# A change to a kernel

A Trainium2 kernel in raw Bass for eight cores. Each change is traced through the code before it is run; then its result is given, and at the end why.

## The inputs

From the reference program:

~~~python
D_MODEL = 1024
BATCH = 8
SEQ = 2048
DEPTH = 1
DEC_BATCH = 128
DEC_SEQ = 1
MIX_WIDTH = 2 * D_MODEL
CONV_CH = MIX_WIDTH // 2
CONV_GROUPS = 16
SHORT_CONV_W = 3
SSM_CH = MIX_WIDTH - CONV_CH
SSM_HEAD_DIM = 64
SSM_HEADS = SSM_CH // SSM_HEAD_DIM
SSM_GROUPS = 2
SSM_STATE = 128
SSM_CONV_W = 4
SSM_CHUNK = 128
XBC_CH = SSM_CH + 2 * SSM_GROUPS * SSM_STATE
IN_COLS = 3 * CONV_CH + SSM_CH + XBC_CH + SSM_HEADS
D_FF = 4 * D_MODEL
ALPHA = (2 * DEPTH) ** 0.25
BETA = (8 * DEPTH) ** -0.25
LN_EPS = 1e-5
RMS_EPS = 1e-5
def setup_inputs(seed: int = 0) -> dict:
    key = jax.random.key(seed)
    ks = jax.random.split(key, 32)
    f32 = jnp.float32
    nrm = lambda k, shape, s: jax.random.normal(k, shape, f32) * s
    dt0 = jnp.exp(jax.random.uniform(ks[20], (DEPTH, SSM_HEADS), f32, np.log(1e-3), np.log(1e-1)))
    return {
        'x_prompt': nrm(ks[0], (BATCH, SEQ, D_MODEL), 1.0),
        'x_sample': nrm(ks[1], (DEC_BATCH, DEC_SEQ, D_MODEL), 1.0),
        'state_conv': nrm(ks[2], (DEPTH, DEC_BATCH, SHORT_CONV_W - 1, CONV_CH), 1.0),
        'state_ssm_conv': nrm(ks[3], (DEPTH, DEC_BATCH, SSM_CONV_W - 1, XBC_CH), 1.0),
        'state_ssm': nrm(ks[4], (DEPTH, DEC_BATCH, SSM_HEADS, SSM_HEAD_DIM, SSM_STATE), 0.1),
        'c_prompt': nrm(ks[5], (BATCH, D_MODEL), 1.0),
        'c_sample': nrm(ks[6], (DEC_BATCH, D_MODEL), 1.0),
        'w_ada': nrm(ks[7], (DEPTH, D_MODEL, 6 * D_MODEL), 0.1 * D_MODEL ** -0.5),
        'b_ada': nrm(ks[8], (DEPTH, 6 * D_MODEL), 0.01),
        'w_in': nrm(ks[9], (DEPTH, D_MODEL, IN_COLS), D_MODEL ** -0.5),
        'conv_w': nrm(ks[10], (DEPTH, SHORT_CONV_W, CONV_CH), SHORT_CONV_W ** -0.5),
        'conv_norm_w': 1.0 + nrm(ks[11], (DEPTH, CONV_CH), 0.02),
        'ssm_conv_w': nrm(ks[12], (DEPTH, SSM_CONV_W, XBC_CH), SSM_CONV_W ** -0.5),
        'ssm_conv_b': nrm(ks[13], (DEPTH, XBC_CH), 0.01),
        'dt_bias': dt0 + jnp.log(-jnp.expm1(-dt0)),
        'a_log': jnp.log(jax.random.uniform(ks[14], (DEPTH, SSM_HEADS), f32, 1.0, 16.0)),
        'd_skip': 1.0 + nrm(ks[15], (DEPTH, SSM_HEADS), 0.02),
        'ssm_norm_w': 1.0 + nrm(ks[16], (DEPTH, SSM_CH), 0.02),
        'w_out': nrm(ks[17], (DEPTH, MIX_WIDTH, D_MODEL), BETA * MIX_WIDTH ** -0.5),
        'ln1_g': 1.0 + nrm(ks[18], (DEPTH, D_MODEL), 0.02),
        'ln1_b': nrm(ks[19], (DEPTH, D_MODEL), 0.01),
        'w_up': nrm(ks[21], (DEPTH, D_MODEL, D_FF), D_MODEL ** -0.5),
        'w_down': nrm(ks[22], (DEPTH, D_FF, D_MODEL), BETA * D_FF ** -0.5),
        'ln2_g': 1.0 + nrm(ks[23], (DEPTH, D_MODEL), 0.02),
        'ln2_b': nrm(ks[24], (DEPTH, D_MODEL), 0.01),
    }
~~~

## The kernel

This version passes the check below. Parts that the changes do not touch are left out, as marked.

~~~python
import numpy as np
from contextlib import ExitStack
import concourse.bass as bass
import concourse.mybir as mybir
from concourse.bass_utils import run_bass_kernel_spmd
F32 = mybir.dt.float32
BF16 = mybir.dt.bfloat16
AF = mybir.ActivationFunctionType
ALU = mybir.AluOpType
AX = mybir.AxisListType
T = 2048
NS = 16
NTOK = T + NS
# ... lines 14 to 16 left out
NSLOT = 5
TILES = [(0, 512), (512, 512), (1024, 512), (1536, 512), (2048, 16)]
ORDER1 = [(0, 512), (512, 512), (1024, 512), (2048, 16), (1536, 512)]
ORDER2 = [(2048, 16), (0, 512), (512, 512), (1024, 512), (1536, 256), (1792, 256)]
V_BADA, V_CW, V_CNW, V_SCW, V_SCB = 0, 48, 72, 80, 128
V_L1G, V_L1B, V_L2G, V_L2B = 140, 148, 156, 164
V_DCH, V_ALCH, V_DTBCH, V_SNWCH = 172, 180, 188, 196
V_ALB, V_DTB, V_DSB = 204, 220, 236
NV = 252
C_ID, C_MLE, C_MGT, C_BONES, C_ONES, C_SEL = 0, 128, 256, 384, 512, 640
NC_ = 656
MASKED = -1e30
def bc(ap, shape):
    return ap.broadcast_to(shape)
def mm(pe, out, pairs):
    last = None
    for i, (l, m) in enumerate(pairs):
        last = pe.matmul(out, lhsT=l, rhs=m, start=(i == 0), stop=(i == len(pairs) - 1))
    return last
def heads(ap):
    return ap.rearrange("p (h x) -> p h x", x=64)
def build_program():
    nc = bass.Bass("TRN2", target_bir_lowering=False)
    din = lambda n, sh: nc.dram_tensor(n, sh, F32, kind="ExternalInput").ap()
    dout = lambda n, sh: nc.dram_tensor(n, sh, F32, kind="ExternalOutput").ap()
    xT_d = din("xT", [4, 128, 4096])
    xsT_d = din("xsT", [1024, NS])
    cT_d = din("cT", [1024, 17])
# ... lines 45 to 51 stand in the diff
    yT_d = dout("yT", [4, 128, 4096])
    ysT_d = dout("ysT", [1024, NS])
    ncp_d = dout("ncp", [128, 16])
    nscp_d = dout("nscp", [128, 36])
    nsp_d = dout("nsp", [128, 1024])
    ncs_d = dout("ncs", [128, 8 * NS * 2])
    nscs_d = dout("nscs", [128, 12 * NS * 3])
    nss_d = dout("nss", [NS, 128, 1024])
    with ExitStack() as es:
        sem = lambda n: es.enter_context(nc.semaphore(n))
        sb = lambda n, sh, dt=F32: es.enter_context(nc.sbuf_tensor("s_" + n, sh, dt))
        R1 = sb("R1", [128, 16 * NTOK], BF16)
# ... lines 64 to 66 left out
        vecs = sb("vecs", [128, NV])
        cst = sb("cst", [128, NC_])
        mod = sb("mod", [128, 48, 17])
        cTf = sb("cTf", [128, 8, 17])
        cTb = sb("cTb", [128, 8, 17], BF16)
        xs = sb("xs", [128, 8, NS])
        identb = sb("identb", [128, 128], BF16)
        bonesb = sb("bonesb", [128, 128], BF16)
        onesb = sb("onesb", [128, 128], BF16)
        DI = sb("DI", [128, 8, 128], BF16)
        maskb = sb("maskb", [128, 4, 128], BF16)
        dtb = sb("dtb", [128, 5, 256])
        zsS = sb("zsS", [128, 8, NS])
        aneg = sb("aneg", [128, 16])
        anegch = sb("anegch", [128, 8])
        wdt = sb("wdt", [128, 8, 16], BF16)
# ... lines 83 to 85 left out
        nscp_sb = sb("nscp_sb", [128, 12, 3])
        stc = sb("stc", [128, 8, NS, 2])
        stsc = sb("stsc", [128, 12, NS, 3])
        ncs_sb = sb("ncs_sb", [128, 8, NS, 2])
        nscs_sb = sb("nscs_sb", [128, 12, NS, 3])
# ... lines 91 to 98 stand in the diff
        R1f = R1.bitcast(F32)
        Ub32 = U.bitcast(F32)
        r2f = lambda off, n: R2[:, off:off + n]
        r2b = lambda off, n: R2b[:, 2 * off:2 * off + n]
        ident = cst[:, C_ID:C_ID + 128]
        mle = cst[:, C_MLE:C_MLE + 128]
        mgt = cst[:, C_MGT:C_MGT + 128]
        ones = cst[:, C_ONES:C_ONES + 128]
        blocks = []
# ... lines 108 to 122 stand in the diff
        for cb, h in ((1, 1), (2, 0), (2, 1), (3, 0), (3, 1)):
            B_OUT[cb, h] = addblk(D_OUT + 2 * cb + h)
        B_UP, B_DN = [], []
        for q in range(4):
            B_UP.append([addblk(D_MLP + 8 * q + i) for i in range(4)])
            B_DN.append([addblk(D_MLP + 8 * q + 4 + i) for i in range(4)])
        late_before = [8 + sum(LATE_ADA[:n]) for n in range(7)]
        late_end = [8] + [B_XBC[n + 1] for n in range(5)]
        d_vecs, d_cst, d_cT, d_xs, d_stc, d_stsc, d_wdt = (sem("d_" + n) for n in ("vecs", "cst", "cT", "xs", "stc", "stsc", "wdt"))
        d_w = [sem(f"d_w{i}") for i in range(NSLOT)]
        d_xin = [sem(f"d_xin{i}") for i in range(4)]
        d_st = [sem(f"d_st{i}") for i in range(4)]
        d_nss = [sem(f"d_nss{i}") for i in range(4)]
        d_out = sem("d_out")
        d_wo = [sem(f"d_wo{i}") for i in range(3)]
# ... lines 138 to 145 stand in the diff
        a_xt, a_btok, a_E, a_L, a_sbf, a_th, a_sq, a_rs = (sem(n) for n in ("a_xt", "a_btok", "a_E", "a_L", "a_sbf", "a_th", "a_sq", "a_rs"))
        v_xd, v_m, v_sadd, v_z, v_gate, v_fin, v_s0 = (sem(n) for n in ("v_xd", "v_m", "v_sadd", "v_z", "v_gate", "v_fin", "v_s0"))
        l_xw, l_ce, l_dec = sem("l_xw"), sem("l_ce"), sem("l_dec")
        sm_dve, sm_act, p_sT, v_rj, p_bcj, l_sd, v_st, p_zs, zs_ok, p_sn = (sem(n) for n in ("sm_dve", "sm_act", "p_sT", "v_rj", "p_bcj", "l_sd", "v_st", "p_zs", "zs_ok", "p_sn"))
        p_g, p_h, p_b, p_q, a_gcs, a_cB, a_sqc, a_rsc, v_pf, v_cA, v_gb, v_ymc, v_cz, l_ncp, l_ncs = (
            sem(n) for n in ("p_g", "p_h", "p_b", "p_q", "a_gcs", "a_cB", "a_sqc", "a_rsc", "v_pf", "v_cA", "v_gb", "v_ymc", "v_cz", "l_ncp", "l_ncs"))
        mm_o, v_xs, v_dns = (sem(n) for n in ("mm_o", "v_xs", "v_dns"))
        LN = [dict((n, sem(f"{n}{j}")) for n in ("v_x", "a_lsq", "p_mean", "p_msq", "v_stat", "a_rstd", "v_ln", "l_ln", "a_ln", "v_sv")) for j in range(2)]
        mm_up, a_rl, v_h, mm_dn, v_res = sem("mm_up"), sem("a_rl"), sem("v_h"), sem("mm_dn"), sem("v_res")
# ... lines 155 to 162 stand in the diff
        Btok = [R1[:, 5120 + i * 256:5376 + i * 256] for i in range(2)]
        A3 = R1[:, 5632:6400].rearrange("p (c x) -> p c x", x=48)
        acs3 = R1[0:48, 6400:8448]
        sqp = R1[:, 8448:10496].rearrange("p (k t) -> p k t", t=256)
        Lq = [R1f[:, 5248 + i * 512:5760 + i * 512].rearrange("p (h s) -> p h s", s=128) for i in range(2)]
        Eq = [R1f[:, 6272 + i * 512:6784 + i * 512].rearrange("p (h s) -> p h s", s=128) for i in range(2)]
        th = R1f[:, 7296:7808].rearrange("p (k t) -> p k t", t=256)
        zs = [r2f(4096 + i * 2048, 2048).rearrange("p (k t) -> p k t", t=256) for i in range(2)]
        sel = r2b(8192, 2048)[0:48, :].rearrange("p (h s) -> p h s", s=128)
        nsel = r2b(9216, 2048)[0:48, :].rearrange("p (h s) -> p h s", s=128)
        Mh = [r2b(10240 + i * 1024, 2048).rearrange("p (h s) -> p h s", s=128) for i in range(2)]
        CE = [r2b(12288 + i * 1024, 2048).rearrange("p (h s) -> p h s", s=128) for i in range(2)]
# ... lines 175 to 181 stand in the diff
        sqs = r2b(1024, 128).rearrange("p (k j) -> p k j", j=NS)
        BCtok = r2f(1088, 512)
        rhsj = [r2f(1600 + i * 512, 512) for i in range(2)]
        T1s = r2f(2624, 1024)
        Stb = [r2f(3648 + i * 1024, 1024).rearrange("p (k n) -> p k n", n=128) for i in range(4)]
        pful = [r2f(i * 2052, 2050) for i in range(2)]
        gcs = [r2f(4104 + i * 512, 512) for i in range(2)]
        cA = [r2f(5128 + i * 512, 512) for i in range(3)]
        cB = [r2f(6664 + i * 512, 512) for i in range(2)]
        gbcv = [r2f(7688 + i * 512, 512) for i in range(3)]
        sqb = [r2b(9224 + i * 256, 512) for i in range(3)]
        rsq = [r2f(9992 + i * 512, 512) for i in range(2)]
# ... lines 194 to 204 left out
        Vv = R1[:, 0:8 * NTOK].rearrange("p (k t) -> p k t", t=NTOK)
        HQ = R1[:, 8 * NTOK:16 * NTOK].rearrange("p (k t) -> p k t", t=NTOK)
        ysTr = ysT_d.rearrange("(k p) t -> p k t", p=128)
        iters = [(kb, cc, i) for kb in range(4) for cc in range(2) for i in range(5)]
        NI = len(iters)
        taps_before = [sum(2 if i < 4 else 3 for (_, _, i) in iters[:s]) for s in range(NI + 1)]
        full_before = [sum(1 for (_, _, i) in iters[:s] if i < 4) for s in range(NI + 1)]
        used_up = {}
# ... lines 213 to 221 stand in the diff
            for b, s in zip(B_CONV[kb], (p_g, p_h, p_b)):
                used_up[b] = (s, 10 * (kb + 1))
        for (cb, h), b in B_OUT.items():
            used_up[b] = (mm_o, 32 + 2 * (cb + 1))
        for q in range(4):
            for n in range(4):
                used_up[B_UP[q][n]] = (mm_up, 40 * q + 10 * (n + 1))
                used_up[B_DN[q][n]] = (mm_dn, 40 * q + 10 * (n + 1))
# ... lines 230 to 241 left out
        loaded = lambda b: (d_w[b % NSLOT], 16 * (b // NSLOT + 1))
        wslot = lambda b: ring[b % NSLOT]
        col = lambda b, kk, cc: wslot(b)[:, kk, cc * 128:(cc + 1) * 128]
        def load_blocks(pool, b0, b1):
            for b in range(b0, b1):
                if b >= NSLOT:
                    pool.wait_ge(*used_up[b - NSLOT])
                pool.dma_start(out=wslot(b)[:, :, :], in_=blocks[b]).then_inc(d_w[b % NSLOT], 16)
        def pe_program(pe):
            def modulation(blk0, blk1):
                for c in range(2 * blk0, 2 * blk1):
# ... lines 253 to 259 stand in the diff
            modulation(0, 8)
            for kx in range(12):
# ... lines 262 to 311 stand in the diff
                for j in range(4):
                    last = pe.matmul(pb[2][:, j * 128:(j + 1) * 128], lhsT=sel[:, 4 * q + j, :], rhs=acs3[:, c * 128:(c + 1) * 128], start=True, stop=True)
                last.then_inc(p_row, 1)
            def segs(c, q):
                if 4 * c + q >= 1:
                    pe.wait_ge(a_L, 4 * c + q)
                pe.matmul(pb[3][:, :], lhsT=identb[:], rhs=maskb[:], start=True, stop=False)
                pe.matmul(pb[3][:, :], lhsT=acs3[:, c * 128:(c + 1) * 128], rhs=nsel[:, 4 * q:4 * q + 4, :], start=False, stop=False)
                for j in range(4):
                    last = pe.matmul(pb[3][:, j * 128:(j + 1) * 128], lhsT=sel[:, 4 * q + j, :], rhs=acs3[:, c * 128:(c + 1) * 128], start=False, stop=(j == 3))
                last.then_inc(p_seg, 1)
            def gate_proj(c, u):
# ... lines 324 to 330 left out
                for cc in range(2):
                    last = mm(pe, pb[7][:, cc * 256:(cc + 1) * 256], [(col(B_Z[ku], kk, cc), Uv[:, kk, (c // 2) * 256:(c // 2 + 1) * 256]) for kk in range(8)])
# ... lines 333 to 338 left out
            def out_heads(m, g):
# ... lines 340 to 344 left out
                for kx in range(4 * g, 4 * g + 4):
                    cs = slice((kx % 4) * 128, (kx % 4 + 1) * 128)
                    pe.matmul(pb[4 + g][:, cs], lhsT=DI[:, kx, :], rhs=ymix[:, 8 + kx, m * 128:(m + 1) * 128], start=True, stop=False)
                    for h2 in range(2):
                        h = 2 * kx + h2
                        hs, ps = slice(h * 64, (h + 1) * 64), slice(h2 * 64, (h2 + 1) * 64)
                        pe.matmul(pb[4 + g][ps, cs], lhsT=xdt[m % 2][:, hs], rhs=Mh[m % 2][:, h, :], start=False, stop=False)
                        last = pe.matmul(pb[4 + g][ps, cs], lhsT=Sbf[:, hs], rhs=CE[m % 2][:, h, :], start=False, stop=True)
                last.then_inc(p_y, 1)
            for c in range(18):
                m = c - 1
                if c < 16:
# ... lines 357 to 359 left out
                    for kx in range(8):
                        last = pe.transpose(out=pbb[0][:, kx * 128:(kx + 1) * 128], in_=ymix[:, 8 + kx, ts_], identity=identb[:])
# ... lines 362 to 364 left out
                    for g in range(2):
                        last = pe.transpose(out=pbb[1][:, 512 + g * 128:512 + (g + 1) * 128], in_=BCT[:, g, ts_], identity=identb[:])
# ... lines 367 to 369 left out
                    for g in range(2):
                        last = pe.matmul(pb[1][:, g * 128:(g + 1) * 128], lhsT=BCT[:, g, ts_], rhs=BCT[:, 2 + g, ts_], start=True, stop=True)
# ... lines 372 to 381 left out
                if c >= 3 and c % 2 == 1:
# ... lines 383 to 386 left out
                    for g in range(2):
                        last = mm(pe, pb[7][:, g * 256:(g + 1) * 256], [(onesb[:], sqp[:, 4 * g + kk, :]) for kk in range(4)])
# ... lines 389 to 393 left out
                if c == 16:
                    pe.wait_ge(v_z, 32)
                    for k in range(8):
                        last = mm(pe, pb[7][:, k * 16:(k + 1) * 16], [(col(B_Z[k // 2], kk, k % 2), Uv[:, kk, T:NTOK]) for kk in range(8)])
                    last.then_inc(p_zs, 1)
                if 1 <= c <= 16:
                    state(m, 1)
                    out_heads(m, 1)
# ... lines 402 to 408 stand in the diff
            last.then_inc(p_sT, 1)
            for j in range(NS):
                pe.wait_ge(v_rj, j + 1)
                if j >= 7:
                    pe.wait_ge(v_st, 4 * (j - 7) + 3)
                mm(pe, pb[1 + j % 7][:, :], [(ones[0:16, :], rhsj[j % 2][0:16, :])]).then_inc(p_bcj, 1)
            pe.wait_ge(sm_act, 7)
            pe.wait_ge(v_st, 4 * NS)
            for g in range(2):
                last = mm(pe, pb[1][:, g * 16:(g + 1) * 16], [(onesb[:], sqs[:, 4 * g + kk, :]) for kk in range(4)])
            last.then_inc(p_sn, 1)
# ... lines 420 to 501 left out
        def act_program(act):
            A = lambda out, in_, func=AF.Copy, **kw: act.activation(out=out, in_=in_, func=func, **kw)
            act.wait_ge(d_cT, 16)
            A(cTb[:], cTf[:]).then_inc(c_act, 1)
            act.wait_ge(d_cst, 16)
            A(identb[:], ident).then_inc(c_act, 1)
            A(bonesb[:], cst[:, C_BONES:C_BONES + 128]).then_inc(c_act, 1)
            A(onesb[:], ones).then_inc(c_act, 1)
            act.wait_ge(d_vecs, 16)
            A(aneg[:], vecs[:, V_ALB:V_ALB + 16], AF.Exp).then_inc(c_act, 1)
            A(anegch[:], vecs[:, V_ALCH:V_ALCH + 8], AF.Exp).then_inc(c_act, 1)
            act.wait_ge(modv, 2)
            for i in range(4):
# ... lines 515 to 564 stand in the diff
                if Q >= 2:
                    act.wait_ge(l_ce, Q - 1)
                A(Eq[q % 2], pb[2][:, :].rearrange("p (h s) -> p h s", s=128), AF.Exp).then_inc(a_E, 1)
            def exp_segs(c, q):
# ... lines 569 to 572 left out
                A(Lq[q % 2], pb[3][:, :].rearrange("p (h s) -> p h s", s=128), AF.Exp).then_inc(a_L, 1)
# ... lines 574 to 719 left out
            def ln2_out(p, kk):
                t0, n = ORDER2[p]
                act.wait_ge(LN[1]["l_ln"], 8 * p + kk + 1)
                A(X1(kk, t0, n), lt1[(8 * p + kk) % 4][:, 0:n], AF.Identity, scale=vecs[:, V_L2G + kk:V_L2G + kk + 1],
                  bias=vecs[:, V_L2B + kk:V_L2B + kk + 1]).then_inc(LN[1]["a_ln"], 1)
# ... lines 725 to 734 left out
        def dve_program(dve):
            def tt(out, in0, in1, op):
                return dve.tensor_tensor(out=out, in0=in0, in1=in1, op=op)
            def ts(out, in0, s1, s2=None, op0=ALU.mult, op1=None):
                if op1 is None:
                    return dve.tensor_scalar(out=out, in0=in0, scalar1=s1, scalar2=None, op0=op0)
                return dve.tensor_scalar(out=out, in0=in0, scalar1=s1, scalar2=s2, op0=op0, op1=op1)
            def stt(out, in0, s, in1, op0=ALU.mult, op1=ALU.add):
                return dve.scalar_tensor_tensor(out=out, in0=in0, scalar=s, in1=in1, op0=op0, op1=op1)
            dve.wait_ge(d_cst, 16)
            dve.wait_ge(d_vecs, 16)
            for kx in range(8):
                last = ts(DI[:, kx, :], ident, vecs[:, V_DCH + kx:V_DCH + kx + 1])
            last.then_inc(c_dve, 1)
            ts(maskb[:], bc(cst[:, C_MGT:C_MGT + 128].unsqueeze(1), [128, 4, 128]), MASKED).then_inc(c_dve, 1)
# ... lines 750 to 759 stand in the diff
            dve.wait_ge(modv, 2)
            for i in range(4):
                dve.wait_ge(d_xin[i], 16)
                for kk in range(1, 8, 2):
                    ts(Uv[:, kk, i * 512:(i + 1) * 512], xin[i][:, kk, :], mod[:, 8 + kk, 0:1], mod[:, kk, 0:1], ALU.mult, ALU.add).then_inc(u_dve, 1)
                if i == 0:
                    dve.wait_ge(d_xs, 16)
# ... lines 767 to 798 stand in the diff
            ts(mod[:, 32:40, :], mod[:, 32:40, :], 1.0, op0=ALU.add).then_inc(modv, 1)
            ts(mod[:, 16:24, :], mod[:, 16:24, :], 1.0, 1.0 / ALPHA, op0=ALU.add, op1=ALU.mult).then_inc(modv, 1)
            ts(mod[:, 40:48, :], mod[:, 40:48, :], 1.0, 1.0 / ALPHA, op0=ALU.add, op1=ALU.mult).then_inc(modv, 1)
            dve.wait_ge(modv, 7)
            tt(A2[:], vecs[:, V_L1G:V_L1G + 8], mod[:, 32:40, 0], ALU.mult).then_inc(modv, 1)
# ... lines 804 to 839 stand in the diff
                for kx in range(kx0, kx0 + 4):
                    stt(ymix[:, 8 + kx, P * 256:(P + 1) * 256], zs[P % 2][:, kx, :], vecs[:, V_SNWCH + kx:V_SNWCH + kx + 1], rstdp[:, kx // 4, :],
                        ALU.mult, ALU.mult).then_inc(v_fin, 1)
            def gate_silu(c, u):
# ... lines 844 to 848 left out
                stt(zs[(c // 2) % 2][:, 2 * ku:2 * ku + 2, :], th, 1.0, pb[7][:, :].rearrange("p (k t) -> p k t", t=256), ALU.add, ALU.mult).then_inc(v_z, 1)
# ... lines 850 to 1082 left out
            dve.wait_ge(LN[1]["v_stat"], 24)
            for kk in range(8):
                ln_scale(LN[1], 5, kk, ORDER2, freed2)
        def pool_program(pool):
            load_blocks(pool, 0, 5)
# ... lines 1088 to 1101 stand in the diff
            pool.wait_ge(ac_dve, 3)
            for c in range(17):
                m = c - 1
                if c >= 1:
                    if m >= 1:
                        pool.wait_ge(a_sbf, 2 * m)
                    pool.tensor_tensor(out=heads(Sst), in0=heads(Sst), in1=bc(dec[:, m * 16:(m + 1) * 16].unsqueeze(2), [128, 16, 64]), op=ALU.mult).then_inc(l_dec, 1)
                if c < 16:
# ... lines 1110 to 1112 left out
                    pool.tensor_tensor(out=heads(xdtw[c % 2]), in0=heads(xTb), in1=bc(wst[:, c * 16:(c + 1) * 16].unsqueeze(2), [128, 16, 64]), op=ALU.mult).then_inc(l_xw, 1)
# ... lines 1114 to 1152 left out
        def sp_program(sp):
            k3 = lambda ap: ap.rearrange("(k p) c -> p k c", p=128)
            tile_kt = lambda d, i: d[i].rearrange("p (k t) -> p k t", t=512)
            sp.dma_start(out=vecs[:], in_=vecs_d).then_inc(d_vecs, 16)
            sp.dma_start(out=cst[:], in_=cst_d).then_inc(d_cst, 16)
            sp.dma_start(out=cTf[:], in_=k3(cT_d)).then_inc(d_cT, 16)
            sp.dma_start(out=xs[:], in_=k3(xsT_d)).then_inc(d_xs, 16)
            sp.dma_start(out=stc[:].rearrange("p a b c -> p (a b c)"), in_=stc_d).then_inc(d_stc, 16)
            sp.dma_start(out=stsc[:].rearrange("p a b c -> p (a b c)"), in_=stsc_d).then_inc(d_stsc, 16)
            for i in range(4):
# ... lines 1163 to 1170 stand in the diff
            sp.dma_start(out=nsp_d, in_=Sst).then_inc(d_out, 16)
            sp.wait_ge(d_out, 48)
            sp.wait_ge(v_fin, 64)
            sp.wait_ge(p_y, 32)
            for j in range(NS):
                if j >= 4:
                    sp.wait_ge(v_st, 4 * (j - 4) + 4)
                    sp.wait_ge(d_nss[j % 4], 16 * (j // 4))
                sp.dma_start(out=Stb[j % 4], in_=sts_d[j].rearrange("p (k n) -> p k n", n=128)).then_inc(d_st[j % 4], 16)
            sp.wait_ge(l_ncp, 8)
            sp.wait_ge(l_ncs, 8)
# ... lines 1182 to 1209 left out
def _blocks(w):
    n = w.shape[1] // 256
    return w.reshape(8, 128, n, 256).transpose(2, 1, 0, 3).reshape(n, 128, 2048)
_CACHE = {}
def kernel(x_prompt, x_sample, state_conv, state_ssm_conv, state_ssm, c_prompt, c_sample,
# ... lines 1215 to 1219 left out
    w_ada, w_in, w_out, w_up, w_down = f(w_ada)[0], f(w_in)[0], f(w_out)[0], f(w_up)[0], f(w_down)[0]
# ... lines 1221 to 1223 left out
    vecs = np.zeros((128, NV), np.float32)
    vecs[:, V_BADA:V_BADA + 48] = _fm(b_ada, 48)
    for tap in range(3):
        vecs[:, V_CW + tap * 8:V_CW + tap * 8 + 8] = _fm(conv_w[tap], 8)
    vecs[:, V_CNW:V_CNW + 8] = _fm(conv_norm_w, 8)
    for tap in range(4):
# ... lines 1230 to 1240 left out
    vecs[:, V_DTB:V_DTB + 16] = dt_bias[None, :]
    vecs[:, V_DSB:V_DSB + 16] = d_skip[None, :]
    consts = np.zeros((128, NC_), np.float32)
    idx = np.arange(128)
    consts[:, C_ID:C_ID + 128] = np.eye(128, dtype=np.float32)
    consts[:, C_MLE:C_MLE + 128] = (idx[:, None] <= idx[None, :])
    consts[:, C_MGT:C_MGT + 128] = (idx[:, None] > idx[None, :])
    consts[:, C_BONES:C_BONES + 128] = ((idx[:, None] // 64) == (idx[None, :] // 64))
    consts[:, C_ONES:C_ONES + 128] = 1.0
# ... lines 1250 to 1256 stand in the diff
        seq += [up_b[q * 4:q * 4 + 4], dn_b[q]]
    wblk = np.ascontiguousarray(np.concatenate(seq, axis=0))
    wdt = np.ascontiguousarray(w_in[:, 5632:5648].reshape(8, 128, 16).transpose(1, 0, 2).reshape(128, 128))
    tiles = lambda xT: np.ascontiguousarray(xT.reshape(8, 128, 4, 512).transpose(2, 1, 0, 3).reshape(4, 128, 4096))
    in_maps = []
    for b in range(8):
        js = slice(16 * b, 16 * b + 16)
        stc = state_conv[0, js]
        stsc = state_ssm_conv[0, js]
        in_maps.append({
            "xT": tiles(x_prompt[b].T),
# ... lines 1268 to 1289 left out
~~~

## The check

Each version is built for the chip and then run in the instruction-level simulator with its race detector on. The run must end, and the outputs must be finite and agree with the reference within bounds. A version can fail by a data race, a semaphore race, a deadlock, NaN or inf, wrong values, a read of memory that it has not written, or a refusal by the build. The simulator fills memory that was never written with NaN and refuses most reads of bytes that still belong to an earlier tile.

## Change 1, to the kernel above

~~~diff
--- before.py
+++ after.py
@@ -45,7 +45,7 @@
     stc_d = din("stc", [128, 8 * NS * 2])
     stsc_d = din("stsc", [128, 12 * NS * 3])
     sts_d = din("sts", [NS, 128, 1024])
-    wblk_d = din("wblk", [90, 128, 2048])
+    wblk_d = din("wblk", [86, 128, 2048])
     wdt_d = din("wdt", [128, 128])
     vecs_d = din("vecs", [128, NV])
     cst_d = din("consts", [128, NC_])
@@ -91,8 +91,10 @@
         xcs = sb("xcs", [128, 12, NS])
         dts = sb("dts", [128, 8, NS])
         small = sb("small", [128, 64])
-        pb = [es.enter_context(nc.psum_tensor(f"pb{i}", [128, 512], F32)) for i in range(8)]
-        pbb = [p.bitcast(BF16) for p in pb]
+        psum = es.enter_context(nc.psum_tensor("pb", [128, 4096], F32))
+        psumb = psum.bitcast(BF16)
+        pb = [psum[:, i * 512:(i + 1) * 512] for i in range(8)]
+        pbb = [psumb[:, i * 1024:(i + 1) * 1024] for i in range(8)]
         ymix = R1[:, :].rearrange("p (k t) -> p k t", t=NTOK)
         Uv = U[:, :].rearrange("p (k t) -> p k t", t=NTOK)
         R2b = R2.bitcast(BF16)
@@ -108,15 +110,14 @@
         def addblk(d):
             blocks.append(wblk_d[d].rearrange("p (k c) -> p k c", c=256))
             return len(blocks) - 1
-        D_ADA, D_XBC, D_DTX, D_Z, D_CONV, D_OUT, D_MLP = 0, 24, 30, 34, 38, 50, 58
-        LATE_ADA = [3, 3, 3, 3, 2, 2]
+        D_ADA, D_XBC, D_Z, D_CONV, D_OUT, D_MLP = 0, 24, 30, 34, 46, 54
+        LATE_ADA = [0, 0, 0, 5, 5, 6]
         B_ADA = [addblk(D_ADA + c) for c in range(8)]
         B_XBC = []
         for n in range(6):
             B_XBC.append(addblk(D_XBC + n))
             for _ in range(LATE_ADA[n]):
                 B_ADA.append(addblk(D_ADA + len(B_ADA)))
-        B_DTX = [addblk(D_DTX + c) for c in range(4)]
         B_Z = [addblk(D_Z + c) for c in range(4)]
         B_CONV = [[addblk(D_CONV + 3 * kb + g) for g in range(3)] for kb in range(4)]
         B_OUT = {}
@@ -138,8 +139,8 @@
         d_x = [sem(f"d_x{i}") for i in range(7)]
         c_act, c_dve = sem("c_act"), sem("c_dve")
         mm_ada, modv, u_act, u_dve, us_ok = sem("mm_ada"), sem("modv"), sem("u_act"), sem("u_dve"), sem("us_ok")
-        mm_x, pre_z, pre_ok, c0_ok, tap, silu, xsc, cs_ok, xcs_ok, pl_x, mm_dt, dts_ok = (
-            sem(n) for n in ("mm_x", "pre_z", "pre_ok", "c0_ok", "tap", "silu", "xsc", "cs_ok", "xcs_ok", "pl_x", "mm_dt", "dts_ok"))
+        mm_x, mm_xs, ac0, a_tail, tap, halo, silu, xsc, cs_ok, xcs_ok, l_ns, mm_dt, dts_ok = (
+            sem(n) for n in ("mm_x", "mm_xs", "ac0", "a_tail", "tap", "halo", "silu", "xsc", "cs_ok", "xcs_ok", "l_ns", "mm_dt", "dts_ok"))
         p_dt, sp_dve, sp_act, p_cum, ac_act, ac_dve, v_a3, p_a3, a_a3 = (
             sem(n) for n in ("p_dt", "sp_dve", "sp_act", "p_cum", "ac_act", "ac_dve", "v_a3", "p_a3", "a_a3"))
         p_xT, p_bT, p_cb, p_row, p_seg, p_y, p_st, p_z, p_ss = (sem(n) for n in ("p_xT", "p_bT", "p_cb", "p_row", "p_seg", "p_y", "p_st", "p_z", "p_ss"))
@@ -155,8 +156,12 @@
         xin = [x.rearrange("p (k t) -> p k t", t=512) for x in (R1f[:, 0:4096], R1f[:, 4096:8192], r2f(12320, 4096), R1f[:, 12352:16448])]
         ustmp = xcs[:, 0:8, :]
         BCT = r2b(0, 4 * T).rearrange("p (k t) -> p k t", t=T)
-        pre = [r2f(4096 + i * 2064, 2051) for i in range(2)]
-        ctmp = [[r2f(8224 + (i * 2 + j) * 512, 512) for j in range(2)] for i in range(4)]
+        xps = [psum[:, i * 1024:(i + 1) * 1024] for i in range(3)]
+        xac = [r2f(4096 + i * 1024, 1024) for i in range(3)]
+        cs1, cs2 = (r2f(7680 + i * 192, 192).rearrange("p (k j) -> p k j", j=NS) for i in range(2))
+        E16 = r2f(10240, 1024)[0:16, :].rearrange("p (h x) -> p h x", x=64)
+        dtr = r2f(11264, 16)[0:16, :]
+        late_ada = lambda c: pb[6][:, (c - 16) * 17:(c - 15) * 17] if c < 46 else pb[7][:, 192 + (c - 46) * 17:209 + (c - 46) * 17]
         xdt = [R1[:, i * 1024:(i + 1) * 1024] for i in range(2)]
         xTb = R1[:, 2048:3072]
         xdtw = [R1[:, 3072 + i * 1024:4096 + i * 1024] for i in range(2)]
@@ -175,7 +180,7 @@
         Sst, Sbf = r2f(14336, 1024), r2b(15360, 1024)
         rstdp = r2f(15872, 512).rearrange("p (g t) -> p g t", t=256)
         dtall, dta, acs, dec, wst = (dtb[:, i, :] for i in range(5))
-        spt = [r2f(4096 + i * 256, 256) for i in range(2)]
+        spt = [r2f(7168 + i * 256, 256) for i in range(2)]
         ch3 = lambda off: r2f(off, 128).rearrange("p (k j) -> p k j", j=NS)
         dtch, dAch, xdts, ysm, gs = (ch3(i * 128) for i in range(5))
         t1s, t2s = r2f(768, 128), r2f(896, 128)
@@ -213,9 +218,7 @@
         for n, b in enumerate(B_ADA):
             used_up[b] = (mm_ada, n + 1)
         for n, b in enumerate(B_XBC):
-            used_up[b] = (mm_x, 10 * (n + 1))
-        for n, b in enumerate(B_DTX):
-            used_up[b] = (mm_dt, n + 1)
+            used_up[b] = (mm_xs, 2 * (n + 1))
         for n, b in enumerate(B_Z):
             used_up[b] = (p_zs, 1)
         for kb in range(4):
@@ -253,7 +256,8 @@
                     b, cc = B_ADA[c // 2], c % 2
                     if cc == 0:
                         pe.wait_ge(*loaded(b))
-                    last = mm(pe, pb[5 + c // 16][:, (c % 16) * 32:(c % 16) * 32 + 17], [(col(b, kk, cc), cTb[:, kk, :]) for kk in range(8)])
+                    out = pb[5][:, c * 32:c * 32 + 17] if c < 16 else late_ada(c)
+                    last = mm(pe, out, [(col(b, kk, cc), cTb[:, kk, :]) for kk in range(8)])
                     if cc == 1:
                         last.then_inc(mm_ada, 1)
             pe.wait_ge(c_act, 1)
@@ -262,50 +266,50 @@
                 b, cc = B_XBC[kx // 2], kx % 2
                 if cc == 0:
                     pe.wait_ge(*loaded(b))
-                for i, (t0, n) in enumerate(TILES):
-                    g = kx * 5 + i
-                    if kx == 0:
-                        if i < 4:
+                for h in range(2):
+                    hh = 2 * kx + h
+                    if hh >= 3:
+                        pe.wait_ge(tap, 3 * (hh - 2))
+                        pe.wait_ge(a_tail, hh - 2)
+                    for i in (2 * h, 2 * h + 1):
+                        if kx == 0:
                             pe.wait_ge(u_act, 4 * (i + 1))
                             pe.wait_ge(u_dve, 4 * (i + 1))
-                        else:
-                            pe.wait_ge(us_ok, 2)
-                    if g >= 5:
-                        ko, io = divmod(g - 5, 5)
-                        if io < 4:
-                            pe.wait_ge(tap, 3 * (ko * 4 + io) + 3)
-                        else:
-                            pe.wait_ge(xsc, ko + 1)
-                    mm(pe, pb[g % 5][:, 0:n], [(col(b, kk, cc), Uv[:, kk, t0:t0 + n]) for kk in range(8)]).then_inc(mm_x, 1)
-                if cc == 1:
+                        last = mm(pe, xps[hh % 3][:, (i % 2) * 512:(i % 2 + 1) * 512], [(col(b, kk, cc), Uv[:, kk, i * 512:(i + 1) * 512]) for kk in range(8)])
+                    last.then_inc(mm_x, 1)
+                if kx == 0:
+                    pe.wait_ge(us_ok, 2)
+                mm(pe, pb[7][:, kx * 16:(kx + 1) * 16], [(col(b, kk, cc), Uv[:, kk, T:NTOK]) for kk in range(8)]).then_inc(mm_xs, 1)
+                if kx == 0:
+                    pe.wait_ge(d_wdt, 16)
+                    for c in range(16):
+                        mm(pe, pb[6][:, c * 16:(c + 1) * 16], [(Uv[:, kk, c * 128:(c + 1) * 128], wdt[:, kk, :]) for kk in range(8)])
+                    mm(pe, pb[6][0:16, 256:272], [(wdt[:, kk, :], Uv[:, kk, T:NTOK]) for kk in range(8)]).then_inc(p_dt, 1)
+                if kx == 2:
+                    pe.wait_ge(ac_dve, 1)
+                    pe.wait_ge(dts_ok, 1)
+                    mm(pe, pb[6][:, 0:256], [(mle, dta)]).then_inc(p_cum, 1)
+                    mm(pe, pb[6][:, 256:512], [(ones, dta)]).then_inc(p_cum, 1)
+                if kx in (5, 6):
+                    n = kx - 5
+                    pe.wait_ge(v_a3, 5)
+                    if n == 1:
+                        pe.wait_ge(a_a3, 1)
+                    for c in range(8):
+                        last = pe.transpose(out=pbb[6][0:48, c * 128:(c + 1) * 128], in_=A3[:, n * 8 + c, :], identity=identb[:])
+                    last.then_inc(p_a3, 1)
+                if kx == 4:
+                    for k in range(8):
+                        last = pe.matmul(pb[7][:, 256 + k * 16:272 + k * 16], lhsT=E16[:, 2 * k:2 * k + 2, :], rhs=dtr, start=True, stop=True)
+                    last.then_inc(mm_dt, 1)
+                if cc == 1 and late_before[kx // 2 + 1] > late_before[kx // 2]:
+                    pe.wait_ge(a_a3, 2)
                     modulation(late_before[kx // 2], late_before[kx // 2 + 1])
-            pe.wait_ge(tap, 144)
-            pe.wait_ge(xsc, 12)
+            pe.wait_ge(ac_dve, 3)
+            pe.wait_ge(silu, 24)
+            pe.wait_ge(a_tail, 24)
+            pe.wait_ge(v_s0, 4)
             pe.wait_ge(modv, 4)
-            for k in range(8):
-                b, cc = B_DTX[k // 2], k % 2
-                if cc == 0:
-                    pe.wait_ge(*loaded(b))
-                last = mm(pe, pb[4][:, k * 16:(k + 1) * 16], [(col(b, kk, cc), Uv[:, kk, T:NTOK]) for kk in range(8)])
-                if cc == 1:
-                    last.then_inc(mm_dt, 1)
-            pe.wait_ge(d_wdt, 16)
-            for c in range(16):
-                last = mm(pe, pb[5][:, c * 16:(c + 1) * 16], [(Uv[:, kk, c * 128:(c + 1) * 128], wdt[:, kk, :]) for kk in range(8)])
-            last.then_inc(p_dt, 1)
-            pe.wait_ge(ac_dve, 1)
-            mm(pe, pb[6][:, 0:256], [(mle, dta)]).then_inc(p_cum, 1)
-            mm(pe, pb[7][:, 0:256], [(ones, dta)]).then_inc(p_cum, 1)
-            pe.wait_ge(v_a3, 5)
-            pe.wait_ge(dts_ok, 1)
-            for n in range(2):
-                for c in range(8):
-                    last = pe.transpose(out=pbb[3 + n][0:48, c * 128:(c + 1) * 128], in_=A3[:, n * 8 + c, :], identity=identb[:])
-                last.then_inc(p_a3, 1)
-            pe.wait_ge(ac_dve, 3)
-            pe.wait_ge(silu, 48)
-            pe.wait_ge(v_s0, 4)
-            pe.wait_ge(a_a3, 2)
             def rows(c, q):
                 if 4 * c + q >= 1:
                     pe.wait_ge(a_E, 4 * c + q)
@@ -402,7 +406,7 @@
                 if c < 16:
                     rows(c, 3)
                     segs(c, 3)
-            pe.wait_ge(xcs_ok, 12)
+            pe.wait_ge(xcs_ok, 1)
             pe.wait_ge(v_fin, 64)
             for k in range(4):
                 last = pe.transpose(out=pb[0][0:16, k * 128:(k + 1) * 128], in_=xcs[:, 8 + k, :], identity=ident)
@@ -515,50 +519,50 @@
                 act.wait_ge(d_xin[i], 16)
                 for kk in range(0, 8, 2):
                     A(Uv[:, kk, i * 512:(i + 1) * 512], xin[i][:, kk, :], AF.Identity, scale=mod[:, 8 + kk, 0:1], bias=mod[:, kk, 0:1]).then_inc(u_act, 1)
-            act.wait_ge(us_ok, 2)
-            act.wait_ge(pre_z, 2)
-            act.wait_ge(u_act, 16)
-            act.wait_ge(u_dve, 16)
-            silu_out = lambda m: ymix[:, 8 + m // 4, (m % 4) * 512:(m % 4 + 1) * 512] if m < 32 else BCT[:, m // 4 - 8, (m % 4) * 512:(m % 4 + 1) * 512]
-            def silu_of(m):
-                act.wait_ge(tap, 3 * m + 3)
-                A(silu_out(m), ctmp[m % 4][1], AF.Silu, bias=vecs[:, V_SCB + m // 4:V_SCB + m // 4 + 1]).then_inc(silu, 1)
-            for kx in range(12):
-                prb = pre[kx % 2]
-                for i in range(4):
-                    m, t0 = kx * 4 + i, i * 512
-                    act.wait_ge(mm_x, kx * 5 + i + 1)
-                    if kx >= 2:
-                        act.wait_ge(tap, 3 * ((kx - 2) * 4 + min(i + 1, 3)) + 3)
-                        act.wait_ge(pl_x, kx - 1)
-                    A(prb[:, 3 + t0:515 + t0], pb[i][:, :]).then_inc(pre_ok, 1)
-                    act.wait_ge(pre_ok, m + 1)
-                    if m >= 4:
-                        act.wait_ge(tap, 3 * (m - 4) + 3)
-                    A(ctmp[m % 4][0], prb[:, t0:t0 + 512], AF.Identity, scale=vecs[:, V_SCW + kx:V_SCW + kx + 1]).then_inc(c0_ok, 1)
-                    if i > 0:
-                        silu_of(m - 1)
-                silu_of(kx * 4 + 3)
-                act.wait_ge(mm_x, kx * 5 + 5)
-                A(nscs_sb[:, kx, :, 2], pb[4][:, 0:16]).then_inc(xsc, 1)
-                act.wait_ge(cs_ok, 4 * (kx + 1))
-                A(xcs[:, kx, :], small[:, 0:16], AF.Silu, bias=vecs[:, V_SCB + kx:V_SCB + kx + 1]).then_inc(xcs_ok, 1)
-            act.wait_ge(mm_dt, 4)
-            A(dts[:].rearrange("p a b -> p (a b)"), pb[4][:, 0:128]).then_inc(dts_ok, 1)
-            act.wait_ge(sp_dve, 1)
-            A(spt[1], spt[0], AF.Abs).then_inc(sp_act, 1)
-            act.wait_ge(sp_act, 1)
-            A(spt[1], spt[1], AF.Exp, scale=-1.0).then_inc(sp_act, 1)
-            act.wait_ge(sp_act, 2)
-            A(spt[1], spt[1], AF.Ln, bias=1.0).then_inc(sp_act, 1)
-            act.wait_ge(p_cum, 2)
-            A(acs, pb[6][:, 0:256]).then_inc(ac_act, 1)
-            A(dec, pb[7][:, 0:256], AF.Exp).then_inc(ac_act, 1)
-            act.wait_ge(ac_dve, 2)
-            A(wst, wst, AF.Exp, scale=-1.0).then_inc(ac_act, 1)
-            for n in range(2):
-                act.wait_ge(p_a3, n + 1)
-                A(acs3[:, n * 1024:(n + 1) * 1024], pbb[3 + n][0:48, 0:1024]).then_inc(a_a3, 1)
+            def silu_of(hh):
+                kx, h = divmod(hh, 2)
+                act.wait_ge(tap, 3 * hh + 3)
+                if h == 1:
+                    act.wait_ge(halo, 3 * kx + 3)
+                out = ymix[:, 8 + kx, h * 1024:(h + 1) * 1024] if kx < 8 else BCT[:, kx - 8, h * 1024:(h + 1) * 1024]
+                A(out, xac[hh % 3], AF.Silu, bias=vecs[:, V_SCB + kx:V_SCB + kx + 1]).then_inc(silu, 1)
+            for hh in range(24):
+                kx, h = divmod(hh, 2)
+                act.wait_ge(mm_x, hh + 1)
+                if hh >= 3:
+                    act.wait_ge(silu, hh - 2)
+                A(xac[hh % 3], xps[hh % 3], AF.Copy, scale=vecs[:, V_SCW + 36 + kx:V_SCW + 37 + kx]).then_inc(ac0, 1)
+                if h == 0 and kx >= 2:
+                    act.wait_ge(halo, 3 * (kx - 1))
+                A(small[:, (kx % 2) * 4:(kx % 2) * 4 + 3] if h == 0 else nscp_sb[:, kx, :], xps[hh % 3][:, 1021:1024]).then_inc(a_tail, 1)
+                if hh >= 1:
+                    silu_of(hh - 1)
+                if hh == 4:
+                    act.wait_ge(sp_dve, 1)
+                    A(spt[1], spt[0], AF.Abs).then_inc(sp_act, 1)
+                    act.wait_ge(sp_act, 1)
+                    A(spt[1], spt[1], AF.Exp, scale=-1.0).then_inc(sp_act, 1)
+                    act.wait_ge(sp_act, 2)
+                    A(spt[1], spt[1], AF.Ln, bias=1.0).then_inc(sp_act, 1)
+                if hh == 7:
+                    act.wait_ge(p_cum, 2)
+                    A(acs, pb[6][:, 0:256]).then_inc(ac_act, 1)
+                    A(dec, pb[6][:, 256:512], AF.Exp).then_inc(ac_act, 1)
+                if hh == 10:
+                    act.wait_ge(ac_dve, 2)
+                    A(wst, wst, AF.Exp, scale=-1.0).then_inc(ac_act, 1)
+                if hh in (13, 15):
+                    n = (hh - 13) // 2
+                    act.wait_ge(p_a3, n + 1)
+                    A(acs3[:, n * 1024:(n + 1) * 1024], pbb[6][0:48, 0:1024]).then_inc(a_a3, 1)
+            silu_of(23)
+            act.wait_ge(mm_xs, 12)
+            act.wait_ge(mm_ada, 24)
+            A(nscs_sb[:, :, :, 2], pb[7][:, 0:192].rearrange("p (k j) -> p k j", j=NS)).then_inc(xsc, 1)
+            act.wait_ge(mm_dt, 1)
+            A(dts[:].rearrange("p a b -> p (a b)"), pb[7][:, 256:384]).then_inc(dts_ok, 1)
+            act.wait_ge(cs_ok, 8)
+            A(xcs[:], cs1, AF.Silu).then_inc(xcs_ok, 1)
             def exp_rows(c, q):
                 Q = 4 * c + q
                 act.wait_ge(p_row, Q + 1)
@@ -750,10 +754,26 @@
             dve.wait_ge(c_act, 6)
             ts(aneg[:], aneg[:], -1.0).then_inc(c_dve, 1)
             ts(anegch[:], anegch[:], -1.0).then_inc(c_dve, 1)
+            for out, sign in ((sel, 1.0), (nsel, -1.0)):
+                ts(out, bc(cst[0:48, C_SEL:C_SEL + 16].unsqueeze(2), [48, 16, 128]), sign).then_inc(v_s0, 1)
+            ts(E16, bc(cst[0:16, C_ID:C_ID + 16].unsqueeze(2), [16, 16, 64]), 1.0).then_inc(c_dve, 1)
+            wb = lambda k: bc(vecs[:, V_SCW + k * 12:V_SCW + k * 12 + 12].unsqueeze(2), [128, 12, NS])
+            dve.wait_ge(d_stsc, 16)
+            tt(cs1, stsc[:, :, :, 0], wb(0), ALU.mult).then_inc(cs_ok, 1)
+            for k in (1, 2):
+                if k == 2:
+                    dve.wait_ge(cs_ok, 3)
+                tt(cs2, stsc[:, :, :, k], wb(k), ALU.mult).then_inc(cs_ok, 1)
+                dve.wait_ge(cs_ok, 2 * k)
+                tt(cs1, cs1, cs2, ALU.add).then_inc(cs_ok, 1)
+            dve.wait_ge(cs_ok, 5)
+            tt(cs1, cs1, bc(vecs[:, V_SCB:V_SCB + 12].unsqueeze(2), [128, 12, NS]), ALU.add).then_inc(cs_ok, 1)
             def mod_bias(grp):
-                dve.wait_ge(mm_ada, 8 * (grp + 1))
-                tt(mod[:, grp * 16:(grp + 1) * 16, :], pb[5 + grp][:, :].rearrange("p (c x) -> p c x", x=32)[:, :, 0:17],
-                   bc(vecs[:, V_BADA + grp * 16:V_BADA + (grp + 1) * 16].unsqueeze(2), [128, 16, 17]), ALU.add).then_inc(modv, 1)
+                dve.wait_ge(mm_ada, (8, 24, 24)[grp])
+                c0, c1 = (0, 16, 46, 48)[grp:grp + 2]
+                src = (pb[5][:, :].rearrange("p (c x) -> p c x", x=32)[:, :, 0:17], pb[6][:, 0:510].rearrange("p (c x) -> p c x", x=17),
+                       pb[7][:, 192:226].rearrange("p (c x) -> p c x", x=17))[grp]
+                tt(mod[:, c0:c1, :], src, bc(vecs[:, V_BADA + c0:V_BADA + c1].unsqueeze(2), [128, c1 - c0, 17]), ALU.add).then_inc(modv, 1)
             mod_bias(0)
             dve.wait_ge(modv, 1)
             ts(mod[:, 8:16, :], mod[:, 8:16, :], 1.0, op0=ALU.add).then_inc(modv, 1)
@@ -767,32 +787,55 @@
                     tt(ustmp, xs[:], mod[:, 8:16, 1:17], ALU.mult).then_inc(us_ok, 1)
                     dve.wait_ge(us_ok, 1)
                     tt(Uv[:, :, T:NTOK], ustmp, mod[:, 0:8, 1:17], ALU.add).then_inc(us_ok, 1)
-            for i in range(2):
-                dve.memset(pre[i][:, 0:3], 0.0).then_inc(pre_z, 1)
-            dve.wait_ge(d_stsc, 16)
-            for kx in range(12):
+            d3 = lambda ap: ap.rearrange("p (c h) -> p c h", h=16)
+            for hh in range(24):
+                kx, h = divmod(hh, 2)
                 w = lambda k: vecs[:, V_SCW + k * 12 + kx:V_SCW + k * 12 + kx + 1]
-                prb = pre[kx % 2]
-                for i in range(4):
-                    m, t0 = kx * 4 + i, i * 512
-                    c0, c1 = ctmp[m % 4]
-                    dve.wait_ge(c0_ok, m + 1)
-                    if m >= 4:
-                        dve.wait_ge(silu, m - 3)
-                    stt(c1, prb[:, t0 + 1:t0 + 513], w(1), c0).then_inc(tap, 1)
-                    dve.wait_ge(tap, 3 * m + 1)
-                    stt(c0, prb[:, t0 + 2:t0 + 514], w(2), c1).then_inc(tap, 1)
-                    dve.wait_ge(tap, 3 * m + 2)
-                    stt(c1, pb[i][:, :], w(3), c0).then_inc(tap, 1)
-                cs = small[:, 0:16]
-                if kx >= 1:
-                    dve.wait_ge(xcs_ok, kx)
-                ts(cs, stsc[:, kx, :, 0], w(0)).then_inc(cs_ok, 1)
-                for k in range(1, 4):
-                    dve.wait_ge(cs_ok, 4 * kx + k)
-                    if k == 3:
-                        dve.wait_ge(xsc, kx + 1)
-                    stt(cs, stsc[:, kx, :, k] if k < 3 else nscs_sb[:, kx, :, 2], w(k), cs).then_inc(cs_ok, 1)
+                ac, ps = xac[hh % 3], xps[hh % 3]
+                dve.wait_ge(a_tail, hh + 1)
+                for d in (1, 2, 3):
+                    if d > 1:
+                        dve.wait_ge(tap, 3 * hh + d - 1)
+                    stt(ac[:, d:1024], ps[:, 0:1024 - d], w(3 - d), ac[:, d:1024]).then_inc(tap, 1)
+                if h == 1:
+                    tail = small[:, (kx % 2) * 4:(kx % 2) * 4 + 3]
+                    dve.wait_ge(a_tail, hh)
+                    for d in (1, 2, 3):
+                        dve.wait_ge(*(tap, 3 * hh + 3) if d == 1 else (halo, 3 * kx + d - 1))
+                        stt(ac[:, 0:d], tail[:, 3 - d:3], w(3 - d), ac[:, 0:d]).then_inc(halo, 1)
+                if hh == 2:
+                    dve.wait_ge(p_dt, 1)
+                    tt(d3(spt[0]), d3(pb[6][:, 0:256]), bc(vecs[:, V_DTB:V_DTB + 16].unsqueeze(1), [128, 16, 16]), ALU.add).then_inc(sp_dve, 1)
+                    dve.tensor_copy(out=dtr, in_=pb[6][0:16, 256:272]).then_inc(dts_ok, 1)
+                if hh == 4:
+                    dve.wait_ge(sp_act, 3)
+                    ts(spt[0], spt[0], 0.0, op0=ALU.max).then_inc(sp_dve, 1)
+                    dve.wait_ge(sp_dve, 2)
+                    tt(dtall, spt[0], spt[1], ALU.add).then_inc(sp_dve, 1)
+                    dve.wait_ge(sp_dve, 3)
+                    dve.wait_ge(c_dve, 5)
+                    tt(d3(dta), d3(dtall), bc(aneg[:, :].unsqueeze(1), [128, 16, 16]), ALU.mult).then_inc(ac_dve, 1)
+                if hh == 8:
+                    dve.wait_ge(ac_act, 2)
+                    tt(wst, acs, pb[6][:, 256:512], ALU.subtract).then_inc(ac_dve, 1)
+                    r1, r2 = d3(spt[0]), d3(spt[1])
+                    dve.tensor_copy(out=A3[:, :, 0:16], in_=d3(acs)).then_inc(v_a3, 1)
+                    dve.wait_ge(v_a3, 1)
+                    tt(r1, d3(acs), A3[:, :, 0:16], ALU.subtract).then_inc(v_a3, 1)
+                    dve.wait_ge(v_a3, 2)
+                    dve.tensor_copy(out=A3[:, :, 16:32], in_=r1).then_inc(v_a3, 1)
+                    dve.wait_ge(v_a3, 3)
+                    tt(r2, r1, A3[:, :, 16:32], ALU.subtract).then_inc(v_a3, 1)
+                    dve.wait_ge(v_a3, 4)
+                    dve.tensor_copy(out=A3[:, :, 32:48], in_=r2).then_inc(v_a3, 1)
+                if hh == 11:
+                    dve.wait_ge(ac_act, 3)
+                    tt(wst, wst, dtall, ALU.mult).then_inc(ac_dve, 1)
+            dve.wait_ge(xsc, 1)
+            tt(cs2, nscs_sb[:, :, :, 2], wb(3), ALU.mult).then_inc(cs_ok, 1)
+            dve.wait_ge(cs_ok, 7)
+            tt(cs1, cs1, cs2, ALU.add).then_inc(cs_ok, 1)
+            dve.wait_ge(dts_ok, 2)
             mod_bias(1)
             mod_bias(2)
             dve.wait_ge(modv, 4)
@@ -804,36 +847,6 @@
             tt(B2[:], vecs[:, V_L1B:V_L1B + 8], mod[:, 32:40, 0], ALU.mult).then_inc(modv, 1)
             dve.wait_ge(modv, 9)
             tt(B2[:], B2[:], mod[:, 24:32, 0], ALU.add).then_inc(modv, 1)
-            d3 = lambda ap: ap.rearrange("p (c h) -> p c h", h=16)
-            dve.wait_ge(p_dt, 1)
-            dve.wait_ge(silu, 48)
-            tt(d3(spt[0]), d3(pb[5][:, 0:256]), bc(vecs[:, V_DTB:V_DTB + 16].unsqueeze(1), [128, 16, 16]), ALU.add).then_inc(sp_dve, 1)
-            dve.wait_ge(sp_act, 3)
-            ts(spt[0], spt[0], 0.0, op0=ALU.max).then_inc(sp_dve, 1)
-            dve.wait_ge(sp_dve, 2)
-            tt(dtall, spt[0], spt[1], ALU.add).then_inc(sp_dve, 1)
-            dve.wait_ge(pl_x, 12)
-            dve.memset(Sst, 0.0).then_inc(v_s0, 1)
-            dve.memset(Sbf, 0.0).then_inc(v_s0, 1)
-            for out, sign in ((sel, 1.0), (nsel, -1.0)):
-                ts(out, bc(cst[0:48, C_SEL:C_SEL + 16].unsqueeze(2), [48, 16, 128]), sign).then_inc(v_s0, 1)
-            dve.wait_ge(sp_dve, 3)
-            dve.wait_ge(c_dve, 4)
-            tt(d3(dta), d3(dtall), bc(aneg[:, :].unsqueeze(1), [128, 16, 16]), ALU.mult).then_inc(ac_dve, 1)
-            dve.wait_ge(ac_act, 2)
-            tt(wst, acs, pb[7][:, 0:256], ALU.subtract).then_inc(ac_dve, 1)
-            r1, r2 = d3(spt[0]), d3(spt[1])
-            dve.tensor_copy(out=A3[:, :, 0:16], in_=d3(acs)).then_inc(v_a3, 1)
-            dve.wait_ge(v_a3, 1)
-            tt(r1, d3(acs), A3[:, :, 0:16], ALU.subtract).then_inc(v_a3, 1)
-            dve.wait_ge(v_a3, 2)
-            dve.tensor_copy(out=A3[:, :, 16:32], in_=r1).then_inc(v_a3, 1)
-            dve.wait_ge(v_a3, 3)
-            tt(r2, r1, A3[:, :, 16:32], ALU.subtract).then_inc(v_a3, 1)
-            dve.wait_ge(v_a3, 4)
-            dve.tensor_copy(out=A3[:, :, 32:48], in_=r2).then_inc(v_a3, 1)
-            dve.wait_ge(ac_act, 3)
-            tt(wst, wst, dtall, ALU.mult).then_inc(ac_dve, 1)
             dve.wait_ge(ac_dve, 3)
             def finish(P, kx0):
                 dve.wait_ge(a_rs, 2 * P + 2)
@@ -1088,14 +1101,12 @@
             pool.dma_start(out=wdt[:], in_=wdt_d.rearrange("p (k c) -> p k c", c=16)).then_inc(d_wdt, 16)
             load_blocks(pool, 5, B_XBC[0] + 1)
             pool.wait_ge(d_stsc, 16)
+            pool.tensor_copy(out=nscs_sb[:, :, :, 0:2], in_=stsc[:, :, :, 1:3]).then_inc(l_ns, 1)
+            pool.wait_ge(u_act, 12)
+            pool.wait_ge(u_dve, 12)
+            pool.memset(Sst, 0.0).then_inc(v_s0, 1)
+            pool.memset(Sbf, 0.0).then_inc(v_s0, 1)
             nxt = B_XBC[0] + 1
-            for kx in range(12):
-                lim = (B_XBC[kx // 2] if kx % 2 else late_end[kx // 2]) + NSLOT
-                load_blocks(pool, nxt, lim)
-                nxt = lim
-                pool.tensor_copy(out=nscs_sb[:, kx, :, 0:2], in_=stsc[:, kx, :, 1:3])
-                pool.wait_ge(pre_ok, kx * 4 + 4)
-                pool.tensor_copy(out=nscp_sb[:, kx, :], in_=pre[kx % 2][:, T:T + 3]).then_inc(pl_x, 1)
             load_blocks(pool, nxt, B_Z[3] + 1)
             nxt = B_Z[3] + 1
             pool.wait_ge(v_s0, 4)
@@ -1163,8 +1174,9 @@
                 if i > 0:
                     sp.wait_ge(*loaded(B_ADA[2 + i]))
                 sp.dma_start(out=xin[i], in_=tile_kt(xT_d, i)).then_inc(d_xin[i], 16)
-            sp.wait_ge(pl_x, 12)
-            sp.wait_ge(xsc, 12)
+            sp.wait_ge(a_tail, 24)
+            sp.wait_ge(xsc, 1)
+            sp.wait_ge(l_ns, 1)
             sp.dma_start(out=nscp_d, in_=nscp_sb[:].rearrange("p a b -> p (a b)")).then_inc(d_out, 16)
             sp.dma_start(out=nscs_d, in_=nscs_sb[:].rearrange("p a b c -> p (a b c)")).then_inc(d_out, 16)
             sp.wait_ge(v_sadd, 32)
@@ -1250,7 +1262,7 @@
     consts[0:48, C_SEL:C_SEL + 16] = np.tile(np.eye(16, dtype=np.float32), (3, 1))
     in_b, out_b = _blocks(w_in[:, 0:5632]), [_blocks(w_out[h * 1024:(h + 1) * 1024]) for h in range(2)]
     up_b, dn_b = _blocks(w_up), [_blocks(w_down[q * 1024:(q + 1) * 1024]) for q in range(4)]
-    seq = [_blocks(w_ada), in_b[16:22], _blocks(np.repeat(w_in[:, 5632:5648], 64, axis=1)), in_b[12:16]]
+    seq = [_blocks(w_ada), in_b[16:22], in_b[12:16]]
     seq += [in_b[g * 4 + kb][None] for kb in range(4) for g in (1, 2, 0)]
     seq += [out_b[h][cb][None] for cb in range(4) for h in range(2)]
     for q in range(4):
~~~

### Trace

1. Hunks in diff order:
   - `wblk_d` goes from 90 to 86 blocks.
   - One `psum` tensor [128, 4096] is sliced into `pb`/`pbb`.
   - `B_DTX` is dropped and `LATE_ADA` becomes [0,0,0,5,5,6].
   - Semaphores are renamed: `mm_xs`, `ac0`, `a_tail`, `halo` and `l_ns` are added.
   - New buffers are `xps` (bank pairs 0-5), `xac`, `cs1`/`cs2`, `E16`, `dtr` and `late_ada`; `spt` moves.
   - `used_up` changes for XBC.
   - The PE projection runs in halves of 1024, with dt, cumulative sums, A3 transposes and late modulation on banks 6 and 7.
   - ACT and DVE convolution loops are rewritten, and `mod_bias` is regrouped.
   - Pool copies `nscs_sb` once and zeroes `Sst`/`Sbf`.
   - SP waits and the host `seq` change.

2. Block counts. The host `seq` gives 24+6+4+12+8+32 = 86. The offsets 0, 24, 30, 34, 46, 54 match these cumulative sums. `late_before` is [8,8,8,8,13,18,24], so modulation runs after kx=7, 9 and 11. This agrees with ring order: XBC0-3 are blocks 8-11, ADA 12-16, XBC4 17, ADA 18-22, XBC5 23, ADA 24-29, Z 30-33.

3. Ring reuse. `used_up[b] = (mm_xs, 2 * (n + 1))` fires on the sample matmul of the odd kx, issued after both halves using that block. The Trainium skill states that matmuls complete in program order, so the slot is free. Pool loads blocks 0-8, then waits on `u_act`/`u_dve` 12. Those depend on the first eight ADA blocks and `xin`, all served by then. No cycle forms.

4. R2 layout in floats: BCT 0-4096, `xac` 4096-7168, `spt` 7168-7680, `cs1` 7680-7872, `cs2` 7872-8064, `sel` 8192-9216, `nsel` to 10240, `E16` to 11264, `dtr` to 11280. `xin[2]` starts at 12320, so the early DVE writes miss it. `Sst` (14336) and `Sbf` lie inside `xin[2]`. Can Pool zero them before it is read? `u_act` 12 and `u_dve` 12 cover i=0..2, which closes this.

5. PSUM pairs. hh=0,1,2 write banks 0-1, 2-3, 4-5. Bank 5 first held the modulation. PE passed `u_dve` before hh=2, and DVE issued those ops after `modv` 2, hence after `mod_bias(0)` read bank 5. For hh=3, `tap` 3 and `a_tail` 1 cover both readers of the pair; at hh=23, `tap` 63 and `a_tail` 21 do so for hh=20. DVE waits on `a_tail` hh+1 before reading, so ACT and DVE never read one bank together. Each matmul writes one bank; vector reads over two banks are allowed on this chip. Each `stt` has a single PSUM input.

6. Convolution values. ACT writes x·w(3) at `V_SCW + 36 + kx`. The taps add w(3-d)·x[t-d] on `ac[:, d:1024]`, each waiting on the previous tap. For h=1 the halo adds `tail[:, 3-d:3]` to `ac[:, 0:d]`; with d=2, t=0 uses x[-2] = tail[1], which is right. The first d waits on `tap`, later ones on `halo`. `silu_of` waits on both. `small` alternates two slots, guarded at kx=2 by `halo` 3. `xac` reuse at hh=3 waits on `silu` 1; that silu was issued at hh=1.

7. Does the AF.Copy form take a pointer scale? The Trainium skill describes scale as an immediate or per-partition pointer, with separate operand handling for Copy. No printed rule refuses it, and the bias stays immediate.

8. Bank 6 chain. PE kx=0 writes dt and raises `p_dt`. DVE hh=2 reads both pieces. PE at kx=2, after hh=5, waits on `ac_dve` 1 and `dts_ok` 1; DVE gives `ac_dve` at hh=4, needing only `mm_x` 5 and `sp_act` 3 from ACT hh=4. ACT hh=7 reads after `p_cum` 2; DVE hh=8 reads after `ac_act` 2; PE kx=5 waits on `v_a3` 5. ACT hh=13 needs `mm_x` 14, issued in kx=6 before PE waits on `a_a3` 1. ACT hh=15 needs `mm_x` 16, issued in kx=7 before `a_a3` 2. No cycle.

9. ACT hh=10 waits on `ac_dve` 2 from DVE hh=8; DVE hh=11 waits on `ac_act` 3. Both are forward. `c_dve` reaches 5 (DI, mask, aneg, anegch, E16), and DVE's wait for 5 precedes `ac_dve` 1, so PE also sees `E16`. The shape [16 heads, 16 samples] of `dtr` times `E16` expands heads to 128 channels, head 2k + p//64, matching the former repeated columns.

10. Bank 7 holds columns 0-192 (xs), 192-226 (late c=46,47) and 256-384 (dt). Could ACT read while PE still writes? ACT waits on `mm_xs` 12 and `mm_ada` 24, the last PE write, then PE waits on `modv` 4. DVE waits on `dts_ok` 2 before `mod_bias(1)` and `(2)`, so ACT has left the bank. `late_ada` ends at column 510 of bank 6.

11. Semaphores with two incrementers. `dts_ok`: the ACT increment follows `mm_dt`, which follows PE's wait for 1, so the order is fixed. `v_s0` has two from DVE and two from Pool, and every printed wait asks for all four.

12. Sample path. `cs_ok` counts 1,2,3,4,5,6 early, then 7 and 8 after `xsc`; each read of `cs1` has its wait, and ACT asks for 8. The bias is added in `cs1`, so Silu needs none. DVE waits for `dts_ok` 2 only after reaching 8, so no cycle with ACT. `zs[1]` later covers `cs1`; the visible chain through ACT's `th` orders it, though the gating lines are left out.

13. Removed waits. The old `u_act` and `u_dve` waits on ACT guarded buffers over `xin`. `ymix` now overlaps `xin[3]` only from about kx=3; by then `mm_x` and `tap` imply that all U ops are done. `nscp`/`nscs` DMAs wait on `a_tail` 24, `xsc` 1 and `l_ns` 1. Remaining uses of changed counters in omitted lines cannot be judged.

14. No printed line yields a fault. The riskiest new access is the shared bank 6 reuse, closed by `pe.wait_ge(v_a3, 5)` and `pe.wait_ge(a_a3, 2)` among other waits; next is the Pool memset, closed by `pool.wait_ge(u_act, 12)` and `pool.wait_ge(u_dve, 12)`. The forecast is a pass, with residual risk in builder rules for the new AP forms.

Verdict before the run: it passes the check (chance of passing: 82 in 100).

### Result

The version passed the check. It also gave the right result on a Trainium2 chip.

## Why change 1 passed

A near version failed with a data race:

~~~text
PsumBankConflict: PSUM bank conflict (core 0): DVE READ(pb) and the earlier Activation READ(pb) both use PSUM bank 1, partitions 0-31, and nothing orders them: the earlier instruction is Activation instruction #24 and engine DVE is only synchronized with Activation instructions through #23.
Prior Instruction I-9083 : ACT Activation out=[dt.float32@s_small_set:[[64, 128], [1, 3]]] in=[dt.float32@pb_set+1021:[[4096, 128], [1, 3]], 0, 1, 0] func=ActivationFunctionType.Copy  update:S[a_tail]++1
[cut]
~~~

From that version to this one:

~~~diff
--- before.py
+++ after.py
@@ -112,5 +112,5 @@
             return len(blocks) - 1
         D_ADA, D_XBC, D_Z, D_CONV, D_OUT, D_MLP = 0, 24, 30, 34, 46, 54
-        LATE_ADA = [0, 0, 4, 4, 4, 4]
+        LATE_ADA = [0, 0, 0, 5, 5, 6]
         B_ADA = [addblk(D_ADA + c) for c in range(8)]
         B_XBC = []
@@ -793,5 +793,5 @@
                 w = lambda k: vecs[:, V_SCW + k * 12 + kx:V_SCW + k * 12 + kx + 1]
                 ac, ps = xac[hh % 3], xps[hh % 3]
-                dve.wait_ge(ac0, hh + 1)
+                dve.wait_ge(a_tail, hh + 1)
                 for d in (1, 2, 3):
                     if d > 1:
~~~

ACT reads each `xps` pair twice: the scaled copy that increments `ac0`, then the tail copy `xps[hh % 3][:, 1021:1024]` that increments `a_tail`. DVE's first tap reads `ps[:, 0:1024 - d]`, which spans both banks of that pair. The rule comes from the PSUM page and from the message: two engines may not access one bank and quadrant at the same time, reads included, so DVE must follow the second ACT read. `dve.wait_ge(a_tail, hh + 1)` does that.

The near version waited on `ac0` instead. ACT instructions count as 6 setup activations, 16 for `Uv` (22 in all), #23 the hh=0 scaled copy and #24 the tail copy. The message names #24, reading `pb_set+1021` into `s_small_set`, with DVE synchronised only through #23. Column 1021 lies in bank 1 (512 to 1023). The DVE read is a tap at hh=0: DVE reads no `xps` pair before it, and at hh=1 the wait for `ac0` 2 would already synchronise DVE past #24.

PE's rewrite of a pair is held separately by `pe.wait_ge(tap, 3 * (hh - 2))` and `pe.wait_ge(a_tail, hh - 2)`. On a chip the near version risks `PSUM_COLLISION` (not run).

The trace in hindsight. The forecast was right. Step 5 decided it: it named `a_tail` hh+1 as what keeps ACT and DVE off one bank, which is the wait the near version lacked, though step 14 ranked the bank 6 reuse and the Pool memset as riskier. Step 7 rested on no printed rule refusing a pointer scale with `AF.Copy`; the build and the chip run settle that this form works. Steps 12 and 13 leaned on left-out lines for the `zs` gating and the remaining uses of changed counters; the clean check shows no fault there in the simulator, and the chip result was right. The message names one fault, and the other differing line, `LATE_ADA`, does not touch it. By the printed code `[0, 0, 4, 4, 4, 4]` would put `pe.wait_ge(a_a3, 2)` at the end of kx=5, before the kx=6 transposes that this count needs. That is a separate deadlock, which the printed part of the message does not report.

To carry over. When a change makes one engine read a PSUM bank twice before another engine reads it, check that what the second engine waits on covers the last read, not only an earlier one; reads against reads collide too.
